# A change to a kernel

A Trainium2 kernel in Tile. Each change is traced through the code before it is run; then its result is given, and at the end why.

## The inputs

From the reference program:

~~~python
D_MODEL = 1024
BATCH = 1
SEQ = 2048
DEPTH = 1
CHUNK = 64
Q_BLOCK = 128
PLE_DIM = 256
D_FF = 4 * D_MODEL
EPS = 1e-6
GLA_HEADS = 4
GLA_DK = D_MODEL // 16
GLA_DV = D_MODEL // 8
GLA_GATE_RANK = 16
GLA_TAU = 16.0
GLA_WIDTH = GLA_HEADS * GLA_DV
MLA_HEADS = 8
MLA_NOPE = 64
MLA_ROPE = 32
MLA_V = 64
MLA_QK = MLA_NOPE + MLA_ROPE
MLA_Q_RANK = 256
MLA_KV_RANK = 128
MLA_WIDTH = MLA_HEADS * MLA_V
ROPE_THETA = 10000.0
D_MIX = GLA_WIDTH + MLA_WIDTH
IN_SPLITS = (GLA_HEADS * GLA_DK, GLA_HEADS * GLA_DK, GLA_WIDTH, GLA_GATE_RANK,
             GLA_WIDTH, MLA_Q_RANK, MLA_KV_RANK, MLA_ROPE)
D_IN = (GLA_HEADS * GLA_DK * 2 + GLA_WIDTH * 2 + GLA_GATE_RANK
        + MLA_Q_RANK + MLA_KV_RANK + MLA_ROPE)
kernel_name = "hymba_gla_mla_hybrid_block"
_drawn_inputs = setup_inputs
def setup_inputs(seed: int = 0) -> dict:
    key = jax.random.key(seed)
    ks = jax.random.split(key, 24)
    f32 = jnp.float32
    def w(k, shape, fan_in):
        return jax.random.normal(k, shape, f32) * (fan_in ** -0.5)
    def gain(k, shape):
        return 1.0 + 0.1 * jax.random.normal(k, shape, f32)
    x = jax.random.normal(ks[0], (BATCH, SEQ, D_MODEL), f32)
    p = jax.random.normal(ks[1], (DEPTH, BATCH, SEQ, PLE_DIM), f32)
    offset = jax.random.randint(ks[2], (BATCH,), 0, 64, dtype=jnp.int32) * CHUNK
    positions = (offset[:, None] + jnp.arange(SEQ, dtype=jnp.int32)[None, :]).astype(jnp.int32)
    return {
        "x": x,
        "p": p,
        "positions": positions,
        "attn_norm": gain(ks[3], (DEPTH, D_MODEL)),
        "w_in": w(ks[4], (DEPTH, D_MODEL, D_IN), D_MODEL),
        "gla_gate_w2": w(ks[5], (DEPTH, GLA_GATE_RANK, GLA_HEADS * GLA_DK), GLA_GATE_RANK),
        "gla_gate_b": 0.1 * jax.random.normal(ks[6], (DEPTH, GLA_HEADS * GLA_DK), f32),
        "gla_out_norm": gain(ks[7], (DEPTH, GLA_DV)),
        "mla_q_norm": gain(ks[8], (DEPTH, MLA_Q_RANK)),
        "mla_w_uq": w(ks[9], (DEPTH, MLA_Q_RANK, MLA_HEADS * MLA_QK), MLA_Q_RANK),
        "mla_kv_norm": gain(ks[10], (DEPTH, MLA_KV_RANK)),
        "mla_w_ukv": w(ks[11], (DEPTH, MLA_KV_RANK, MLA_HEADS * (MLA_NOPE + MLA_V)), MLA_KV_RANK),
        "qk_norm_q": gain(ks[12], (DEPTH, MLA_QK)),
        "qk_norm_k": gain(ks[13], (DEPTH, MLA_QK)),
        "w_out": w(ks[14], (DEPTH, D_MIX, D_MODEL), D_MIX),
        "mlp_norm": gain(ks[15], (DEPTH, D_MODEL)),
        "w_mlp_up": w(ks[16], (DEPTH, D_MODEL, D_FF), D_MODEL),
        "w_mlp_down": w(ks[17], (DEPTH, D_FF, D_MODEL), D_FF),
        "ple_norm": gain(ks[18], (DEPTH, D_MODEL)),
        "w_ple_gate": w(ks[19], (DEPTH, D_MODEL, D_MODEL), D_MODEL),
        "b_ple_gate": 0.1 * jax.random.normal(ks[20], (DEPTH, D_MODEL), f32),
        "w_ple_proj": w(ks[21], (DEPTH, PLE_DIM, D_MODEL), PLE_DIM),
    }
def setup_inputs(seed=0):
    import zlib
    import numpy as np
    out = dict(_drawn_inputs(seed))
    spreads = {}
    factors = {'gla_gate_b': 8.791,
     'mla_q_norm': 8.0,
     'mla_kv_norm': 4.197,
     'qk_norm_q': 7.749,
     'qk_norm_k': 7.59,
     'ple_norm': 17.191,
     'b_ple_gate': 17.477,
     'gla_gate_w2': 3.769,
     'gla_out_norm': 3.813}
    for name, (base, spread) in spreads.items():
        noise = np.random.default_rng([zlib.crc32(name.encode()), seed]).standard_normal(out[name].shape)
        drawn = base * np.exp(spread * noise) if base else spread * noise
        out[name] = __import__('jax').numpy.asarray(drawn.astype(out[name].dtype))
    for name, factor in factors.items():
        out[name] = (out[name] * factor).astype(out[name].dtype)
    return out
~~~

## The kernel

This version passes the check below. Parts that the changes do not touch are left out, as marked.

~~~python
import math
from contextlib import ExitStack
import numpy as np
import concourse.bass as bass
import concourse.tile as tile
from concourse import mybir
from concourse.masks import make_identity
from concourse._compat import with_exitstack
F32 = mybir.dt.float32
F32R = mybir.dt.float32r
BF16 = mybir.dt.bfloat16
I32 = mybir.dt.int32
U8 = mybir.dt.uint8
AF = mybir.ActivationFunctionType
ALU = mybir.AluOpType
AX = mybir.AxisListType
PSUM = bass.MemoryType.PSUM
DRAM = bass.MemoryType.DRAM
P = 128
S = 2048
D = 1024
NT = S // P
BLK = 512
NB = S // BLK
FF = 4096
PLE = 256
EPS = 1e-6
GH, GK, GV = 4, 64, 128
RANK = 16
TAU = 16.0
MH, NOPE, ROPE, MV = 8, 64, 32, 64
QK = NOPE + ROPE
QR, KVR = 256, 128
THETA = 10000.0
O_GQ, O_GK, O_GV, O_LOW, O_GR, O_C = 0, 256, 512, 1024, 1040, 1552
# ... lines 36 to 41 stand in the diff
                qk_norm_k, w_out, mlp_norm, w_mlp_up, w_mlp_down, ple_norm, w_ple_gate,
                b_ple_gate, w_ple_proj, out):
    nc = tc.nc
    V, A, G, T = nc.vector, nc.scalar, nc.gpsimd, nc.tensor
    dma = nc.sync.dma_start
    x, p, out = x[0], p[0, 0], out[0]
    w_in, w_uq, w_ukv, w_o = w_in[0], mla_w_uq[0], mla_w_ukv[0], w_out[0]
    w_up, w_down, w_gate, w_proj = w_mlp_up[0], w_mlp_down[0], w_ple_gate[0], w_ple_proj[0]
    const = ctx.enter_context(tc.tile_pool(name="const", bufs=1))
    small = ctx.enter_context(tc.tile_pool(name="small", bufs=4))
    dram = ctx.enter_context(tc.tile_pool(name="dram", bufs=1, space=DRAM))
# ... lines 53 to 74 stand in the diff
        T.matmul(o, lhsT=a[1], rhs=b[0], start=False, stop=last)
    def rstd_of(ss, n, shape):
        v = small.tile(shape, F32, name="rs_v")
        V.tensor_scalar(out=v, in0=ss, scalar1=1.0 / n, scalar2=EPS, op0=ALU.mult, op1=ALU.add)
        y = small.tile(shape, F32, name="rs_y")
        A.activation(y, v.bitcast(I32), AF.Exp, bias=y0_b, scale=Y0_S)
        for _ in range(3):
            a = small.tile(shape, F32, name="rs_a")
            G.tensor_tensor(out=a, in0=y, in1=y, op=ALU.mult)
            V.scalar_tensor_tensor(out=a, in0=a, scalar=-0.5, in1=v, op0=ALU.mult, op1=ALU.mult)
            r = small.tile(shape, F32, name="rs_y")
# ... lines 86 to 108 stand in the diff
    gn = ca.tile([P, 1], F32, name="gn")
    dma(out=gn, in_=gla_out_norm[0].unsqueeze(1))
    V.tensor_scalar(out=gn, in0=gn, scalar1=0.5, scalar2=None, op0=ALU.mult)
    gcol = []
    for nm, src, sc in (("gcq", qk_norm_q, 1.0 / math.sqrt(QK)), ("gck", qk_norm_k, 1.0)):
        g = ca.tile([QK, 1], F32, name=nm)
        V.memset(g, 1.0)
        dma(out=g[0:NOPE], in_=src[0, 0:NOPE].unsqueeze(1))
# ... lines 117 to 119 left out
    ones_col = ca.tile([P, 1], F32, name="ones_col")
    V.memset(ones_col, 1.0)
    tri = ca.tile([P, P], F32, name="tri")
    V.memset(tri, 1.0 / TAU)
    G.affine_select(out=tri, in_=tri, pattern=[[1, P]], compare_op=ALU.is_ge, fill=0.0,
                    base=0, channel_multiplier=-1)
    eye8 = ca.tile([P, P], U8, name="eye8")
    V.tensor_copy(out=eye8, in_=ident)
    LV = [64, 32, 16, 8, 4, 2, 1]
    masks = {}
    NF = ROPE // 2
    cst = ca.tile([P, NT, 2, NF], F32, name="cst")
    rope_g = []
    for nm, src in (("q", qk_norm_q), ("k", qk_norm_k)):
        gb = ca.tile([P, ROPE], F32, name=f"gb{nm}")
        dma(out=gb, in_=src[0, NOPE:QK].partition_broadcast(P))
        rope_g.append(gb)
    with tc.tile_pool(name="setup", bufs=1, side="right") as su:
        for h in LV:
            m = su.tile([P, 64], F32, name=f"mf{h}")
            V.memset(m, 1.0)
            mv = m.rearrange("p (a i) -> p a i", i=h)
            G.affine_select(out=mv, in_=mv, pattern=[[-2 * h, 64 // h], [0, h]],
# ... lines 143 to 150 stand in the diff
        pos_f = su.tile([NT, P], F32, name="pos_f")
        V.tensor_copy(out=pos_f, in_=pos_i)
        pp = ps_tp()
        T.transpose(pp[:, 0:NT], pos_f, ident[:NT, :NT])
        pos = su.tile([P, NT], F32, name="pos")
        V.tensor_copy(out=pos, in_=pp[:, 0:NT])
# ... lines 157 to 167 left out
        V.tensor_scalar(out=k_t, in0=ang, scalar1=1.0 / TWO_PI, scalar2=MAGIC, op0=ALU.mult, op1=ALU.add)
        V.tensor_scalar(out=k_t, in0=k_t, scalar1=MAGIC, scalar2=None, op0=ALU.subtract)
        red = su.tile([P, NT, NF], F32, name="red")
        V.scalar_tensor_tensor(out=red, in0=k_t, scalar=-C1, in1=ang, op0=ALU.mult, op1=ALU.add)
        V.scalar_tensor_tensor(out=red, in0=k_t, scalar=-C2, in1=red, op0=ALU.mult, op1=ALU.add)
        V.scalar_tensor_tensor(out=red, in0=k_t, scalar=-C3, in1=red, op0=ALU.mult, op1=ALU.add)
        V.tensor_scalar(out=red, in0=red, scalar1=LIM, scalar2=-LIM, op0=ALU.min, op1=ALU.max)
        A.activation(cst[:, :, 1], red, AF.Sin)
        A.activation(red, red, AF.Abs)
        V.tensor_scalar(out=red, in0=red, scalar1=-1.0, scalar2=math.pi / 2, op0=ALU.mult, op1=ALU.add)
        A.activation(cst[:, :, 0], red, AF.Sin)
    pge = ExitStack()
    def rpool(name, bufs, st):
        return st.enter_context(tc.tile_pool(name=name, bufs=bufs, side="right", reuse_waits="tile"))
    xp = rpool("xp", 2, pge)
# ... lines 183 to 185 left out
    ml = rpool("ml", 2, pge)
    def wtiles(srcs):
        res = []
        for k in range(8):
            raw = rawp.tile([P, WW], F32, name="raw")
            o = 0
            for (c0, n_) in srcs:
# ... lines 193 to 218 stand in the diff
            A.activation(dk, dk, AF.Exp)
            G.tensor_tensor(out=dk, in0=gk.rearrange("p g (c t) -> p (g c) t", t=P), in1=dk, op=ALU.mult)
            ps = ps_tp().rearrange("p (a t) -> p a t", t=P)
            for a in range(4):
                T.transpose(ps[:, a], dk[:, a], ident)
            kdT = gw.tile([P, 2, 2, P], F32, name="kdT")
            A.copy(out=kdT.rearrange("p g c t -> p (g c) t"), in_=ps)
            ctx_.update(eb=eb, qe=qe, kdT=kdT, st=st8[u])
# ... lines 227 to 242 stand in the diff
            bv = bt.rearrange("p (a two i) -> p a two i", two=2, i=lv)
            dl = tmp([P, 512], "dl")
            dv = dl.rearrange("p (a two i) -> p a two i", two=2, i=lv)
            ref = bv[:, :, 0, lv - 1:lv].broadcast_to([P, na, lv])
# ... lines 247 to 316 stand in the diff
        wk_ = ml.tile([P, 2, 512], F32R, name="wkv", bufs=1)
        for k in range(2):
# ... lines 319 to 329 stand in the diff
        gt = b * 4 + tt
        ts_ = slice(tt * P, (tt + 1) * P)
        h0 = c * 4
        qn = ml.tile([P, 4, QK], F32, name="qn")
        kn = ml.tile([P, 4, QK], F32, name="kn", bufs=1)
        ssq = ml.tile([P, 2, 4], F32, name="ssq")
        ps = ps_mm()
        for k in range(2):
            mm3(ps[:, :384], (cT[:, 0, k, ts_], cT[:, 1, k, ts_]), (wu[:, 0, k], wu[:, 1, k]), k == 0, k == 1)
        pv = ps[:, :384].rearrange("p (h d) -> p h d", d=QK)
        V.tensor_copy(out=qn, in_=pv)
# ... lines 341 to 347 stand in the diff
        V.tensor_copy(out=kn[:, :, 0:NOPE], in_=pv[:, :, 0:NOPE])
# ... lines 349 to 357 stand in the diff
        V.tensor_tensor(out=kn[:, :, 0:NOPE], in0=kn[:, :, 0:NOPE],
                        in1=rs[:, 4:8].unsqueeze(2).broadcast_to([P, 4, NOPE]), op=ALU.mult)
        V.tensor_tensor(out=kn[:, :, NOPE:], in0=rs[:, 4:8].unsqueeze(2).broadcast_to([P, 4, ROPE]),
                        in1=krr[:, tt].unsqueeze(1).broadcast_to([P, 4, ROPE]), op=ALU.mult)
# ... lines 362 to 364 left out
        V.tensor_tensor(out=qa, in0=qro, in1=rt[0][:, tt].unsqueeze(1).broadcast_to([P, 4, ROPE]), op=ALU.mult)
        V.tensor_tensor(out=qb, in0=qro, in1=rt[1][:, tt].unsqueeze(1).broadcast_to([P, 4, ROPE]), op=ALU.mult)
        V.tensor_tensor(out=qro[:, :, 0:16], in0=qa[:, :, 0:16], in1=qb[:, :, 16:32], op=ALU.subtract)
        V.tensor_tensor(out=qro[:, :, 16:32], in0=qa[:, :, 16:32], in1=qb[:, :, 0:16], op=ALU.add)
        for src, dst, g in ((qn, qd, gcol[0]), (kn, kd, gcol[1])):
            tp = ps_tp().rearrange("p (a t) -> p a t", t=P)
# ... lines 371 to 379 left out
    pend = []
    mla_q = []
    def drain(n=1):
        for _ in range(n):
            if pend:
                pend.pop(0)()
    def drain_mla(n=1):
        for _ in range(n):
            if mla_q:
                mla_q.pop(0)()
    for b in range(NB):
        nT = [nTp.tile([P, 2, 4, BLK], F32R, name=f"nT{i}") for i in range(2)]
        for tt in range(4):
# ... lines 393 to 399 stand in the diff
                    kk = i * 4 + k
                    T.transpose(tp[:, k], n[:, kk * P:(kk + 1) * P], ident)
                ts_ = slice(tt * P, (tt + 1) * P)
                split(nT[i][:, 0, :, ts_], nT[i][:, 1, :, ts_], tp)
        def nst(k, ts_):
            t_ = nT[k // 4]
# ... lines 406 to 408 left out
        for gi, gb in enumerate(rope_g):
            gbv = gb.rearrange("p (a i) -> p a i", a=2).unsqueeze(1).broadcast_to([P, 4, 2, NF])
            for ti in range(2):
                t_ = ml.tile([P, 4, 2, NF], F32, name=f"rt{gi}{ti}", bufs=1)
# ... lines 413 to 418 left out
        lowT = gin.tile([RANK + 1, BLK], F32, name="lowT", bufs=1)
        krr = ml.tile([P, 4, ROPE], F32, name="krr")
        kss = ml.tile([P, 4], F32, name="kss")
        for tt in range(4):
# ... lines 423 to 429 left out
            kr = c[:, QR + RANK + 1:]
            A.copy(out=kr, in_=ps[:, QR + RANK:XW])
            sq = ml.tile([P, QR], BF16, name="csq", bufs=1)
            ss = small.tile([P, 1], F32, name="css")
# ... lines 434 to 441 stand in the diff
            G.tensor_tensor(out=rb, in0=kr, in1=rt[3][:, tt], op=ALU.mult)
            G.tensor_tensor(out=krr[:, tt, 0:16], in0=ra[:, 0:16], in1=rb[:, 16:32], op=ALU.subtract)
            G.tensor_tensor(out=krr[:, tt, 16:32], in0=ra[:, 16:32], in1=rb[:, 0:16], op=ALU.add)
            tp = ps_tp().rearrange("p (a t) -> p a t", t=P)
            for k in range(2):
                T.transpose(tp[:, k], c[:, k * P:(k + 1) * P], ident)
            T.transpose(tp[:RANK + 1, 2], c[:, QR:QR + RANK + 1], ident)
# ... lines 449 to 470 stand in the diff
        gvs = []
        wy = wtiles([(O_C + QR, KVR), (O_GV, 192)])
        for tt in range(4):
            if tt % 2 == 0:
                gvs.append(gin.tile([P, 2, GH * GV], F32, name="gv"))
# ... lines 476 to 478 left out
                mm3(ps[:, :320], nst(k, ts_), wy[k], k == 0, k == 7)
            c = ml.tile([P, KVR], F32, name="ckv")
            A.copy(out=gvs[tt // 2][:, tt % 2, 0:192], in_=ps[:, KVR:320])
            sq = ml.tile([P, QR], BF16, name="csq", bufs=1)
# ... lines 483 to 490 stand in the diff
            drain()
        for c in range(2):
            def load(c=c, box={}):
                box[c] = mla_weights(c)
            box = {}
# ... lines 496 to 499 left out
        for tt in range(4):
# ... lines 501 to 505 left out
            drain()
            drain_mla()
        gss = [gin.tile([P, GH, 256], F32, name="gs") for _ in range(2)]
        for j in range(4):
            if j % 2 == 0:
                wr = wtiles([(O_GR + j * P, 256)])
# ... lines 512 to 521 left out
            drain(2)
            drain_mla()
        gqk = []
        for c0, nm, sc in ((O_GQ, "gq", GK ** -0.5), (O_GK, "gk", 1.0)):
            pair = [gin.tile([P, 2, 256], F32, name=nm) for _ in range(2)]
            wg = wtiles([(c0, 256)])
            for j in range(2):
                ps = ps_mm()
                js = slice(j * P, (j + 1) * P)
# ... lines 531 to 534 left out
                drain(2)
                drain_mla()
            gqk.append(pair)
        drain(len(pend))
        for u in range(2):
            pend += gla_pieces(u, b * BLK + u * 256, gqk[0][u], gqk[1][u], gvs[u], gss[u], bts[u])
    drain_mla(len(mla_q))
    pge.close()
    pat = ExitStack()
# ... lines 544 to 697 stand in the diff
        for i in range(2):
            tp = ps_tp().rearrange("p (a t) -> p a t", t=P)
            for k in range(4):
                kk = i * 4 + k
                T.transpose(tp[:, k], n[:, kk * P:(kk + 1) * P], ident)
            split(dst[:, 0, i * 4:i * 4 + 4, ts_], dst[:, 1, i * 4:i * 4 + 4, ts_], tp)
    for H in range(2):
        t0 = H * 1024
        mix = []
        for c in range(2):
            m = xTp.tile([P, 2, 8, BLK], F32R, name="xT")
            for k in range(8):
                raw = rw.tile([P, 512], F32, name="raw2")
# ... lines 711 to 713 left out
        hts = []
        for tt in range(8):
# ... lines 716 to 729 left out
        for tt in range(8):
# ... lines 731 to 761 left out
        rT = [xTp.tile([P, 2, 8, BLK], F32R, name="xT") for _ in range(2)]
        pT = [ap_.tile([P, 2, 512], F32R, name="a").rearrange("p l (k t) -> p l k t", k=2) for _ in range(4)]
        for tt in range(8):
            pr = wk.tile([P, PLE], F32, name="prow", bufs=2)
            dma(out=pr, in_=p[t0 + tt * P:t0 + (tt + 1) * P, :])
            tp = ps_tp().rearrange("p (a t) -> p a t", t=P)
            for k in range(2):
                T.transpose(tp[:, k], pr[:, k * P:(k + 1) * P], ident)
# ... lines 770 to 779 stand in the diff
                ps = ps_big()
                r_ = rT[tt // 4]
                for k in range(8):
                    mm3(ps[:, 0], (r_[:, 0, k, ts_], r_[:, 1, k, ts_]), (w[k][:, 0], w[k][:, 1]), k == 0, k == 7)
# ... lines 784 to 798 left out
def kernel(**inputs):
# ... lines 800 to 806 left out
    for name in _INS:
        a = _np.ascontiguousarray(inputs[name])
        arrays[f"in_{name}_dram"] = a
        args.append(nc.dram_tensor(f"in_{name}_dram", a.shape, _mybir.dt.from_np(a.dtype), kind="ExternalInput").ap())
    for i, (shape, dtype) in enumerate(_OUTS):
        dt = _mybir.dt.from_np(_np.dtype(dtype))
        args.append(nc.dram_tensor(f"out_{i}_dram", shape, dt, kind="ExternalOutput").ap())
# ... lines 814 to 818 left out
~~~

## The check

Each version is built for the chip and then run in the instruction-level simulator with its race detector on. The run must end, and the outputs must be finite and agree with the reference within bounds. A version can fail by a data race, a semaphore race, a deadlock, NaN or inf, wrong values, a read of memory that it has not written, or a refusal by the build. The simulator fills memory that was never written with NaN and refuses most reads of bytes that still belong to an earlier tile. Tile gives a tile its slot at its first write; tiles of one tag take their slots in the order in which the code first writes them, while other ready work may be reordered; a deadlock over slots is found when the kernel is built.

## Change 1, to the kernel above

~~~diff
--- before.py
+++ after.py
@@ -36,6 +36,7 @@
 CW = QR + KVR + ROPE
 NEG = -1e30
 WW = 320
+VW = 2 * MV + 2
 @with_exitstack
 def hymba_block(ctx, tc, x, p, positions, attn_norm, w_in, gla_gate_w2, gla_gate_b,
                 gla_out_norm, mla_q_norm, mla_w_uq, mla_kv_norm, mla_w_ukv, qk_norm_q,
@@ -53,22 +54,28 @@
     psG = ctx.enter_context(tc.tile_pool(name="psG", bufs=2, space=PSUM))
     def ps_big():
         return psG.tile([P, 2, 512], F32, name="big")
+    def ps_gp():
+        return psG.tile([P, 2, 512], F32, name="big")[:, 0]
     def ps_tp():
         return psG.tile([P, 512], F32, name="tp", bufs=2)
     def ps_mm():
         return psG.tile([P, 512], F32, name="mm", bufs=2)
     qd = dram.tile([MH, QK, 2, S], F32, name="qd")
     kd = dram.tile([MH, QK, 2, S], F32, name="kd")
-    vd = dram.tile([MH, P, NT, 2 * MV], F32, name="vd")
+    vd = dram.tile([MH, P, NT, VW], F32, name="vd")
     mixd = dram.tile([8, P, S], F32, name="mixd")
     ident = const.tile([P, P], F32, name="ident")
     make_identity(nc, ident)
     y0_b = const.tile([P, 1], F32, name="y0_b")
     V.memset(y0_b, 0.5 * math.log(2.0) * (127.0 - 0.0430))
     Y0_S = -0.5 * math.log(2.0) / float(1 << 23)
-    def split(hi, lo, src):
-        A.copy(out=hi, in_=src)
-        V.tensor_tensor(out=lo, in0=src, in1=hi, op=ALU.subtract)
+    def split(hi, lo, src, gain=None):
+        if gain is None:
+            A.copy(out=hi, in_=src)
+            V.tensor_tensor(out=lo, in0=src, in1=hi, op=ALU.subtract)
+        else:
+            A.activation(hi, src, AF.Copy, scale=gain)
+            V.scalar_tensor_tensor(out=lo, in0=src, scalar=gain, in1=hi, op0=ALU.mult, op1=ALU.subtract)
     def mm3(o, a, b, first, last):
         T.matmul(o, lhsT=a[0], rhs=b[0], start=first, stop=False)
         T.matmul(o, lhsT=a[0], rhs=b[1], start=False, stop=False)
@@ -86,23 +93,29 @@
             V.scalar_tensor_tensor(out=r, in0=a, scalar=1.5, in1=y, op0=ALU.add, op1=ALU.mult)
             y = r
         return y
-    def norm_rows(work, xt, gain, inplace=False):
+    def norm_rows(work, xt, gain=None, inplace=False):
         sq = work.tile([P, D], BF16, name="nsq", bufs=1)
         ss = small.tile([P, 1], F32, name="nss")
         A.activation(sq, xt, AF.Square, accum_out=ss)
         r = rstd_of(ss, D, [P, 1])
         n = xt if inplace else work.tile([P, D], F32, name="nrm")
-        V.scalar_tensor_tensor(out=n, in0=xt, scalar=r, in1=gain, op0=ALU.mult, op1=ALU.mult)
+        if gain is None:
+            V.tensor_scalar(out=n, in0=xt, scalar1=r, scalar2=None, op0=ALU.mult)
+        else:
+            V.scalar_tensor_tensor(out=n, in0=xt, scalar=r, in1=gain, op0=ALU.mult, op1=ALU.mult)
         return n
+    def gain_cols(pool, name, vec, n):
+        g = pool.tile([P, n], F32, name=name)
+        for k in range(n):
+            dma(out=g[:, k:k + 1], in_=vec[k * P:(k + 1) * P].unsqueeze(1))
+        return g
     pgl = ExitStack()
     ca = pgl.enter_context(tc.tile_pool(name="ca", bufs=1))
     gin = pgl.enter_context(tc.tile_pool(name="gin", bufs=3))
     gw = pgl.enter_context(tc.tile_pool(name="gw", bufs=1))
-    gain_a = ca.tile([P, D], F32, name="gain_a")
-    dma(out=gain_a, in_=attn_norm[0].partition_broadcast(P))
-    gain_c = ca.tile([P, QR + KVR], F32, name="gain_c")
-    dma(out=gain_c[:, 0:QR], in_=mla_q_norm[0].partition_broadcast(P))
-    dma(out=gain_c[:, QR:], in_=mla_kv_norm[0].partition_broadcast(P))
+    gain_a = gain_cols(ca, "gain_a", attn_norm[0], 8)
+    gain_q = gain_cols(ca, "gain_q", mla_q_norm[0], 2)
+    gain_kv = gain_cols(ca, "gain_kv", mla_kv_norm[0], 1)
     w2 = ca.tile([RANK + 1, GH * GK], F32, name="w2")
     dma(out=w2[0:RANK], in_=gla_gate_w2[0])
     dma(out=w2[RANK:RANK + 1], in_=gla_gate_b)
@@ -143,8 +156,8 @@
                             compare_op=ALU.is_ge, fill=0.0, base=0, channel_multiplier=1)
             G.affine_select(out=mv, in_=mv, pattern=[[2 * h, 64 // h], [0, h]],
                             compare_op=ALU.is_ge, fill=0.0, base=h - 1, channel_multiplier=-1)
-            mm = ca.tile([P, 4, 64], U8, name=f"mk{h}")
-            V.tensor_copy(out=mm, in_=m.unsqueeze(1).broadcast_to([P, 4, 64]))
+            mm = ca.tile([P, 8, 64], U8, name=f"mk{h}")
+            V.tensor_copy(out=mm, in_=m.unsqueeze(1).broadcast_to([P, 8, 64]))
             masks[h] = mm
         pos_i = su.tile([NT, P], I32, name="pos_i")
         dma(out=pos_i, in_=positions[0].rearrange("(a b) -> a b", b=P))
@@ -193,26 +206,35 @@
                 dma(out=raw[:, o:o + n_], in_=w_in[k * P:(k + 1) * P, c0:c0 + n_])
                 o += n_
             w = wp.tile([P, 2, WW], F32R, name="w")
-            split(w[:, 0, :o], w[:, 1, :o], raw[:, :o])
+            split(w[:, 0, :o], w[:, 1, :o], raw[:, :o], gain_a[:, k:k + 1])
             res.append((w[:, 0, :o], w[:, 1, :o]))
         return res
     def tmp(shape, nm):
         return gw.tile(shape, F32, name=nm, tag="tmp", bufs=6)
-    st8 = []
+    st8, xq8, sz = [], [], []
+    for lst, nm, w_ in ((st8, "st", P), (xq8, "xq", 64)):
+        for i in range(2):
+            t_ = ca.tile([P, 4, 2, w_], F32, name=f"{nm}{i}")
+            G.memset(t_, 0.0)
+            lst.append(t_)
     for i in range(2):
-        t_ = ca.tile([P, 2, 4, P], F32, name=f"st{i}")
+        t_ = ca.tile([P, 2, 2, GV], F32, name=f"sz{i}")
         G.memset(t_, 0.0)
-        st8.append(t_)
-    state_box = [gw.tile([P, 2, GV], F32, name="state", bufs=2)]
-    G.memset(state_box[0], 0.0)
+        sz.append(t_)
+    sz_n = [0]
+    hones = ca.tile([P, 2], F32, name="hones")
+    G.memset(hones, 0.0)
+    for j in range(2):
+        G.memset(hones[j * 64:(j + 1) * 64, j:j + 1], 1.0)
+    xq_n = [0]
     def gla_pieces(u, tok0, gq, gk, gv, gs, bt):
         ctx_ = {}
         def setup():
             eb = gw.tile([P, 2, 2, P], F32, name="eb")
             A.activation(eb.rearrange("p g c t -> p (g c t)"), bt, AF.Exp)
-            qe = gw.tile([P, 2, 2, P], F32, name="qe")
-            G.tensor_tensor(out=qe.rearrange("p g c t -> p (g c t)"), in0=gq.rearrange("p g t -> p (g t)"),
-                            in1=eb.rearrange("p g c t -> p (g c t)"), op=ALU.mult)
+            qe = gw.tile([P, 4, P], F32, name="qe")
+            G.tensor_tensor(out=qe, in0=gq.rearrange("p g (c t) -> p (g c) t", t=P),
+                            in1=eb.rearrange("p g c t -> p (g c) t"), op=ALU.mult)
             dk = tmp([P, 4, P], "dk")
             bc = bt.rearrange("p (a t) -> p a t", t=P)
             G.tensor_tensor(out=dk, in0=bc[:, :, P - 1:P].broadcast_to([P, 4, P]), in1=bc, op=ALU.subtract)
@@ -227,16 +249,12 @@
             st = st8[u]
             pr = tmp([P, 2, 256], "pr")
             G.tensor_tensor(out=pr, in0=gq, in1=gk, op=ALU.mult)
-            ps = ps_big()
-            for c in range(2):
-                for g in range(2):
-                    for j in range(2):
-                        js = slice(j * 64, j * 64 + 64)
-                        T.matmul(ps[:, j, c * 2 + g:c * 2 + g + 1], lhsT=pr[js, g, c * P:(c + 1) * P],
-                                 rhs=ones_col[js], start=True, stop=True)
-            for j in range(2):
-                V.copy_predicated(st[:, j], eye8.unsqueeze(1).broadcast_to([P, 4, P]),
-                                  ps[:, j, 0:4].unsqueeze(2).broadcast_to([P, 4, P]))
+            ps = ps_gp()
+            for a in range(4):
+                T.matmul(ps[:, a * 2:a * 2 + 2], lhsT=pr.rearrange("p g (c t) -> p (g c) t", t=P)[:, a],
+                         rhs=hones, start=True, stop=True)
+            V.copy_predicated(st.rearrange("p a j t -> p (a j) t"), eye8.unsqueeze(1).broadcast_to([P, 8, P]),
+                              ps[:, 0:8].unsqueeze(2).broadcast_to([P, 8, P]))
         def level(lv):
             st = ctx_["st"]
             na = 512 // (2 * lv)
@@ -247,70 +265,62 @@
             G.tensor_tensor(out=dv[:, :, 1], in0=bv[:, :, 1], in1=ref, op=ALU.subtract)
             G.tensor_tensor(out=dv[:, :, 0], in0=ref, in1=bv[:, :, 0], op=ALU.subtract)
             A.activation(dl, dl, AF.Exp)
-            xl = tmp([P, 2, 256], "xl")
-            xv = xl.rearrange("p g (a two i) -> p (g a) two i", two=2, i=lv)
             qv = gq.rearrange("p g (a two i) -> p (g a) two i", two=2, i=lv)
             kv_ = gk.rearrange("p g (a two i) -> p (g a) two i", two=2, i=lv)
-            V.tensor_tensor(out=xv[:, :, 1], in0=qv[:, :, 1], in1=dv[:, :, 1], op=ALU.mult)
-            V.tensor_tensor(out=xv[:, :, 0], in0=kv_[:, :, 0], in1=dv[:, :, 0], op=ALU.mult)
-            ps = ps_big()
-            for c in range(2):
-                for g in range(2):
-                    for j in range(2):
-                        js = slice(j * 64, j * 64 + 64)
-                        xc = xl[js, g, c * P:(c + 1) * P]
-                        cg = c * 2 + g
-                        T.matmul(ps[:, j, cg * 64:(cg + 1) * 64].rearrange("p (a i) -> p a i", i=lv), lhsT=xc,
-                                 rhs=xc.rearrange("p (a two i) -> p a two i", two=2, i=lv)[:, :, 1],
-                                 start=True, stop=True)
+            xq = xq8[xq_n[0] % 2]
+            xq_n[0] += 1
+            xv = xq.rearrange("p a j (b i) -> p a j b i", i=lv)
+            n4 = na // 4
+            for j in range(2):
+                js = slice(j * 64, j * 64 + 64)
+                V.tensor_tensor(out=xv[js, :, j], in0=qv[js, :, 1].rearrange("p (a b) i -> p a b i", b=n4),
+                                in1=dv[js, :, 1].rearrange("p (a b) i -> p a b i", b=n4), op=ALU.mult)
+            V.tensor_tensor(out=dv[:, :, 0], in0=kv_[:, :, 0], in1=dv[:, :, 0], op=ALU.mult)
+            ps = ps_gp().rearrange("p (a n) -> p a n", n=P)
+            for a in range(4):
+                T.matmul(ps[:, a], lhsT=dl[:, a * P:(a + 1) * P], rhs=xq[:, a].rearrange("p j n -> p (j n)"),
+                         start=True, stop=True)
             V.copy_predicated(
-                st.rearrange("p j cg (a two i) -> p j (cg a) two i", two=2, i=lv)[:, :, :, 1],
-                masks[lv].rearrange("p cg (a i) -> p (cg a) i", i=lv).unsqueeze(1).broadcast_to(
-                    [P, 2, 256 // lv, lv]),
-                ps[:, :, 0:256].rearrange("p j (a i) -> p j a i", i=lv))
+                st.rearrange("p a j (b two i) -> p (a j b) two i", two=2, i=lv)[:, :, 1],
+                masks[lv].rearrange("p c (b i) -> p (c b) i", i=lv),
+                ps.rearrange("p a (b i) -> p (a b) i", i=lv))
         def chunk(c):
             st, qe, eb, kdT = ctx_["st"], ctx_["qe"], ctx_["eb"], ctx_["kdT"]
-            state = state_box[0]
-            po2 = ps_big()
+            state, new = sz[sz_n[0] % 2], sz[(sz_n[0] + 1) % 2]
+            sz_n[0] += 1
+            po = ps_gp().rearrange("p (g j t) -> p g j t", g=2, j=2)
             for g in range(2):
                 for j in range(2):
                     h = g * 2 + j
-                    T.matmul(po2[:, j, g * P:(g + 1) * P], lhsT=gv[:, c, h * GV:(h + 1) * GV],
-                             rhs=st[:, j, c * 2 + g], start=True, stop=False)
-                for j in range(2):
-                    js = slice(j * 64, j * 64 + 64)
-                    T.matmul(po2[:, j, g * P:(g + 1) * P], lhsT=state[js, g], rhs=qe[js, g, c],
-                             start=False, stop=True)
-            po = po2[:, :, 0:256].rearrange("p j (g t) -> p j g t", g=2)
+                    T.matmul(po[:, g, j], lhsT=gv[:, c, h * GV:(h + 1) * GV],
+                             rhs=st[:, g * 2 + c, j], start=True, stop=False)
+                    T.matmul(po[:, g, j], lhsT=state[:, g, j], rhs=qe[:, g * 2 + c], start=False, stop=True)
             pk = ps_tp().rearrange("p (g v) -> p g v", v=GV)
             for h in range(GH):
                 js = slice((h % 2) * 64, (h % 2) * 64 + 64)
                 T.matmul(pk[js, h // 2], lhsT=kdT[:, h // 2, c, js], rhs=gv[:, c, h * GV:(h + 1) * GV],
                          start=True, stop=True)
-            new = gw.tile([P, 2, GV], F32, name="state", bufs=2)
             for g in range(2):
-                V.scalar_tensor_tensor(out=new[:, g], in0=state[:, g], scalar=eb[:, g, c, P - 1:P],
-                                       in1=pk[:, g], op0=ALU.mult, op1=ALU.add)
-            state_box[0] = new
-            os_ = tmp([P, 2, 2, P], "os")
+                for j in range(2):
+                    js = slice(j * 64, j * 64 + 64)
+                    V.scalar_tensor_tensor(out=new[js, g, j], in0=state[js, g, j], scalar=eb[js, g, c, P - 1:P],
+                                           in1=pk[js, g], op0=ALU.mult, op1=ALU.add)
+            os_ = tmp([P, GH, P], "os")
+            po = po.rearrange("p g j t -> p (g j) t")
             A.activation(os_, po, AF.Square)
-            o1 = tmp([P, 2, 2, P], "o1")
-            cs_ = slice(c * P, (c + 1) * P)
-            V.tensor_tensor(out=o1, in0=po, in1=gs[:, :, cs_].rearrange("p (g j) t -> p j g t", j=2), op=ALU.mult)
+            o1 = tmp([P, GH, P], "o1")
+            V.tensor_tensor(out=o1, in0=po, in1=gs[:, :, c * P:(c + 1) * P], op=ALU.mult)
             pm = ps_tp()
-            for j in range(2):
-                for g in range(2):
-                    T.matmul(pm[:, j * 2 + g:j * 2 + g + 1], lhsT=os_[:, j, g], rhs=ones_col, start=True, stop=True)
+            for h in range(GH):
+                T.matmul(pm[:, h:h + 1], lhsT=os_[:, h], rhs=ones_col, start=True, stop=True)
             r = rstd_of(pm[:, 0:GH], GV, [P, GH])
             pb = ps_tp().rearrange("p (a t) -> p a t", t=P)
             for h in range(GH):
                 T.transpose(pb[:, h], r[:, h:h + 1].broadcast_to([P, P]), ident)
-            of = tmp([P, 2, 2, P], "of")
-            V.scalar_tensor_tensor(out=of.rearrange("p j g t -> p (j g) t"), in0=pb, scalar=gn,
-                                   in1=o1.rearrange("p j g t -> p (j g) t"), op0=ALU.mult, op1=ALU.mult)
+            of = tmp([P, GH, P], "of")
+            V.scalar_tensor_tensor(out=of, in0=pb, scalar=gn, in1=o1, op0=ALU.mult, op1=ALU.mult)
             t0 = tok0 + c * P
-            for j in range(2):
-                dma(out=mixd[j:GH:2, :, t0:t0 + P].rearrange("k p t -> p k t"), in_=of[:, j])
+            dma(out=mixd[0:GH, :, t0:t0 + P].rearrange("k p t -> p k t"), in_=of)
         return [setup] + [lambda l=l: level(l) for l in LV] + [lambda c=c: chunk(c) for c in range(2)]
     def mla_weights(c):
         wu = ml.tile([P, 2, 2, 384], F32R, name="wu", bufs=1)
@@ -319,11 +329,11 @@
             for o, n_ in ((0, 192), (192, 192)):
                 raw = rawp.tile([P, WW], F32, name="raw")
                 dma(out=raw[:, :n_], in_=w_uq[k * P:(k + 1) * P, c * 384 + o:c * 384 + o + n_])
-                split(wu[:, 0, k, o:o + n_], wu[:, 1, k, o:o + n_], raw[:, :n_])
+                split(wu[:, 0, k, o:o + n_], wu[:, 1, k, o:o + n_], raw[:, :n_], gain_q[:, k:k + 1])
         for o in (0, 256):
             raw = rawp.tile([P, WW], F32, name="raw")
             dma(out=raw[:, :256], in_=w_ukv[:, c * 512 + o:c * 512 + o + 256])
-            split(wk_[:, 0, o:o + 256], wk_[:, 1, o:o + 256], raw[:, :256])
+            split(wk_[:, 0, o:o + 256], wk_[:, 1, o:o + 256], raw[:, :256], gain_kv)
         return wu, wk_
     def mla_tile(b, tt, c, wts, cT, krr, kss, rt):
         wu, wk_ = wts
@@ -341,7 +351,8 @@
         sq = ml.tile([P, 4, QK], F32, name="qsq")
         A.activation(sq, pv, AF.Square)
         V.tensor_reduce(out=ssq[:, 0], in_=sq, axis=AX.X, op=ALU.add)
-        vt = ml.tile([P, 4, 2, MV], F32R, name="vt")
+        vt = ml.tile([P, 4, VW], F32R, name="vt")
+        V.memset(vt[:, :, MV:MV + 2].bitcast(F32), 1.0)
         ps = ps_mm()
         mm3(ps, (cT[:, 0, 2, ts_], cT[:, 1, 2, ts_]), (wk_[:, 0], wk_[:, 1]), True, True)
         pv = ps.rearrange("p (h d) -> p h d", d=NOPE + MV)
@@ -349,9 +360,9 @@
         sq = ml.tile([P, 4, QK], F32, name="qsq")
         A.activation(sq[:, :, 0:NOPE], pv[:, :, 0:NOPE], AF.Square)
         V.tensor_reduce(out=ssq[:, 1], in_=sq[:, :, 0:NOPE], axis=AX.X, op=ALU.add)
-        split(vt[:, :, 0], vt[:, :, 1], pv[:, :, NOPE:])
+        split(vt[:, :, 0:MV], vt[:, :, MV + 2:], pv[:, :, NOPE:])
         dma(out=vd[h0:h0 + 4, :, gt].rearrange("h p d -> p h d"),
-            in_=vt.bitcast(F32).rearrange("p h a d -> p h (a d)"))
+            in_=vt.bitcast(F32))
         V.tensor_scalar(out=ssq[:, 1], in0=ssq[:, 1], scalar1=kss[:, tt:tt + 1], scalar2=None, op0=ALU.add)
         rs = rstd_of(ssq.rearrange("p a h -> p (a h)"), QK, [P, 8])
         V.tensor_tensor(out=qn, in0=qn, in1=rs[:, 0:4].unsqueeze(2).broadcast_to([P, 4, QK]), op=ALU.mult)
@@ -393,7 +404,7 @@
             r0 = (b * 4 + tt) * P
             xt = xp.tile([P, D], F32, name="xt")
             dma(out=xt, in_=x[r0:r0 + P, :])
-            n = norm_rows(xp, xt, gain_a, inplace=True)
+            n = norm_rows(xp, xt, inplace=True)
             for i in range(2):
                 tp = ps_tp().rearrange("p (a t) -> p a t", t=P)
                 for k in range(4):
@@ -434,8 +445,7 @@
             A.activation(sq, c[:, 0:QR], AF.Square, accum_out=ss)
             A.activation(sq[:, 0:ROPE], kr, AF.Square, accum_out=kss[:, tt:tt + 1])
             r = rstd_of(ss, QR, [P, 1])
-            V.scalar_tensor_tensor(out=c[:, 0:QR], in0=c[:, 0:QR], scalar=r,
-                                   in1=gain_c[:, 0:QR], op0=ALU.mult, op1=ALU.mult)
+            V.tensor_scalar(out=c[:, 0:QR], in0=c[:, 0:QR], scalar1=r, scalar2=None, op0=ALU.mult)
             ra = small.tile([P, ROPE], F32, name="kra")
             rb = small.tile([P, ROPE], F32, name="krb")
             G.tensor_tensor(out=ra, in0=kr, in1=rt[2][:, tt], op=ALU.mult)
@@ -449,22 +459,22 @@
             split(cT[:, 0, 0:2, ts_], cT[:, 1, 0:2, ts_], tp[:, 0:2])
             V.tensor_copy(out=lowT[:, ts_], in_=tp[:RANK + 1, 2])
             drain(2)
-        ps = ps_big()
-        for c in range(4):
-            T.matmul(ps[:, c // 2, (c % 2) * 256:(c % 2 + 1) * 256], lhsT=lowT[:, c * P:(c + 1) * P],
-                     rhs=w2, start=True, stop=True)
-        la = gin.tile([P, 4, 256], F32, name="la", bufs=1)
-        lav = la.rearrange("p (a c) f -> p a (c f)", a=2)
-        A.activation(lav, ps, AF.Abs)
-        A.activation(lav, lav, AF.Exp, scale=-1.0)
-        A.activation(lav, lav, AF.Ln, bias=ones_col)
-        V.scalar_tensor_tensor(out=lav, in0=ps, scalar=0.0, in1=lav, op0=ALU.min, op1=ALU.subtract)
         bts = []
         for u in range(2):
+            ps = ps_gp()
+            for c in range(2):
+                T.matmul(ps[:, c * 256:(c + 1) * 256], lhsT=lowT[:, (u * 2 + c) * P:(u * 2 + c + 1) * P],
+                         rhs=w2, start=True, stop=True)
+            la = tmp([P, 512], "la")
+            A.activation(la, ps, AF.Abs)
+            A.activation(la, la, AF.Exp, scale=-1.0)
+            A.activation(la, la, AF.Ln, bias=ones_col)
+            V.scalar_tensor_tensor(out=la, in0=ps, scalar=0.0, in1=la, op0=ALU.min, op1=ALU.subtract)
+            la = la.rearrange("p (c f) -> p c f", c=2)
             ps = ps_tp().rearrange("p (g c t) -> p g c t", g=2, c=2)
             for c in range(2):
                 for g in range(2):
-                    T.matmul(ps[:, g, c], lhsT=la[:, u * 2 + c, g * P:(g + 1) * P], rhs=tri, start=True, stop=True)
+                    T.matmul(ps[:, g, c], lhsT=la[:, c, g * P:(g + 1) * P], rhs=tri, start=True, stop=True)
             bt = gin.tile([P, 512], F32, name="bt")
             A.copy(out=bt, in_=ps.rearrange("p g c t -> p (g c t)"))
             bts.append(bt)
@@ -483,8 +493,7 @@
             ss = small.tile([P, 1], F32, name="css")
             A.activation(sq[:, 0:KVR], ps[:, 0:KVR], AF.Square, accum_out=ss)
             r = rstd_of(ss, KVR, [P, 1])
-            V.scalar_tensor_tensor(out=c, in0=ps[:, 0:KVR], scalar=r,
-                                   in1=gain_c[:, QR:], op0=ALU.mult, op1=ALU.mult)
+            V.tensor_scalar(out=c, in0=ps[:, 0:KVR], scalar1=r, scalar2=None, op0=ALU.mult)
             tp = ps_tp().rearrange("p (a t) -> p a t", t=P)
             T.transpose(tp[:, 0], c, ident)
             split(cT[:, 0, 2, ts_], cT[:, 1, 2, ts_], tp[:, 0])
@@ -544,154 +553,161 @@
     ah = rpool("ah", 2, pat)
     aw = rpool("aw", 2, pat)
     def load_head(h):
-        kT = ah.tile([QK, 2, S], F32R, name="kT")
-        vv = ah.tile([P, NT, 2 * MV], F32R, name="vv")
+        kT = ah.tile([QK + 1, 2, S], F32R, name="kT")
+        vv = ah.tile([P, NT, VW], F32R, name="vv")
         for l in range(2):
-            dma(out=kT[:, l].bitcast(F32), in_=kd[h, :, l])
+            dma(out=kT[0:QK, l].bitcast(F32), in_=kd[h, :, l])
+        G.memset(kT[QK:QK + 1, 0].bitcast(F32), 1.0)
         dma(out=vv.bitcast(F32), in_=vd[h])
         return kT, vv
-    def scores(kT, qT, s_, i):
-        n = (i + 1) * P
-        ns = -(-n // 512)
-        if ns == 3:
-            w_ = -(-n // 96) * 32
-            ws = [w_, w_, n - 2 * w_]
-        else:
-            ws = [n // ns] * ns
-        qs = slice(s_ * P, (s_ + 1) * P)
-        nt_ = -(-ns // 2)
-        nm = aw.tile([P, 1], F32, name="nm", bufs=4)
-        mx = aw.tile([P, 2], F32, name="mx", bufs=4) if nt_ > 1 else None
-        res, c0 = [], 0
-        for a in range(nt_):
-            wl = ws[2 * a:2 * a + 2]
+    def shift_pieces(h, jb, kT):
+        qT = ah.tile([QK + 1, 2, BLK], F32R, name="qT", bufs=3)
+        for l in range(2):
+            dma(out=qT[0:QK, l].bitcast(F32), in_=qd[h, :, l, jb * BLK:(jb + 1) * BLK])
+        nm = aw.tile([P, 4], F32, name="nm", bufs=3)
+        seq = []
+        for s_ in range(4):
+            n = (jb * 4 + s_ + 1) * P
+            ns = -(-n // 512)
+            ws = [n // P // ns + (1 if a < n // P % ns else 0) for a in range(ns)]
+            mx = aw.tile([P, 4], F32, name="mx", bufs=4) if ns > 1 else None
+            def strip(s_, a, c0, w_, ns, mx):
+                ps = ps_tp()
+                T.matmul(ps[:, :w_], lhsT=qT[0:QK, 0, s_ * P:(s_ + 1) * P], rhs=kT[0:QK, 0, c0:c0 + w_],
+                         start=True, stop=True)
+                if a == ns - 1:
+                    V.memset(ps[0:64, w_ - 64:w_], NEG)
+                if ns == 1:
+                    V.tensor_reduce(out=nm[:, s_:s_ + 1], in_=ps[:, :w_], axis=AX.X, op=ALU.max, negate=True)
+                else:
+                    V.tensor_reduce(out=mx[:, a:a + 1], in_=ps[:, :w_], axis=AX.X, op=ALU.max)
+                    if a == ns - 1:
+                        V.tensor_reduce(out=nm[:, s_:s_ + 1], in_=mx[:, :ns], axis=AX.X, op=ALU.max, negate=True)
+            c0 = 0
+            for a, w_ in enumerate(ws):
+                seq.append(lambda s_=s_, a=a, c0=c0, w_=w_ * P, ns=ns, mx=mx: strip(s_, a, c0, w_, ns, mx))
+                c0 += w_ * P
+        def row():
+            ps = ps_tp()
+            for s_ in range(4):
+                T.transpose(ps[0:1, s_ * P:(s_ + 1) * P], nm[:, s_:s_ + 1], ident)
+            A.copy(out=qT[QK:QK + 1, 0], in_=ps[0:1])
+        seq.append(row)
+        return qT, seq
+    def attend(h, jb, kT, vv, qT, others):
+        npair = 2 * jb + 2
+        box, phs = {}, {}
+        def sc(pr_):
             ps = ps_big()
-            st0 = c0
-            for e, w_ in enumerate(wl):
-                mm3(ps[:, e, :w_], (qT[:, 0, qs], qT[:, 1, qs]),
-                    (kT[:, 0, c0:c0 + w_], kT[:, 1, c0:c0 + w_]), True, True)
-                c0 += w_
-            if a == nt_ - 1:
-                V.memset(ps[0:64, len(wl) - 1, wl[-1] - 64:wl[-1]], NEG)
-            view = ps[:, :len(wl), :wl[0]]
-            if nt_ == 1:
-                V.tensor_reduce(out=nm, in_=view, axis=AX.XY, op=ALU.max, negate=True)
+            cols = []
+            for e in range(2):
+                kb = pr_ * 2 + e
+                c0 = max(0, kb - 4 * jb) * P
+                ks = slice(kb * P, (kb + 1) * P)
+                o = ps[:, e, c0:]
+                T.matmul(o, lhsT=kT[:, 0, ks], rhs=qT[:, 0, c0:], start=True, stop=False)
+                T.matmul(o, lhsT=kT[0:QK, 0, ks], rhs=qT[0:QK, 1, c0:], start=False, stop=False)
+                T.matmul(o, lhsT=kT[0:QK, 1, ks], rhs=qT[0:QK, 0, c0:], start=False, stop=True)
+                cols.append(c0)
+            pe = aw.tile([P, 2, 512], F32, name="pe", bufs=3)
+            ph = aw.tile([P, 2, 2, 512], F32R, name="ph", bufs=3)
+            if cols[1] == 0:
+                A.activation(pe, ps, AF.Exp)
+                split(ph[:, 0], ph[:, 1], pe)
             else:
-                V.tensor_reduce(out=mx[:, a:a + 1], in_=view, axis=AX.XY, op=ALU.max)
-            res.append((view, st0, sum(wl), len(wl)))
-        if nt_ > 1:
-            V.tensor_reduce(out=nm, in_=mx, axis=AX.X, op=ALU.max, negate=True)
-        return res, nm
-    def softmax(res, nm):
-        pe = aw.tile([P, S], F32, name="pe", bufs=4)
-        ls = aw.tile([P, 2], F32, name="ls", bufs=4)
-        rl = aw.tile([P, 1], F32, name="rl", bufs=4)
-        for a, (view, st0, w_, k) in enumerate(res):
-            A.activation(pe[:, st0:st0 + w_].rearrange("p (k w) -> p k w", k=k), view, AF.Exp, bias=nm,
-                         accum_out=ls[:, a:a + 1])
-        if len(res) > 1:
-            V.tensor_tensor(out=rl, in0=ls[:, 0:1], in1=ls[:, 1:2], op=ALU.add)
-            V.reciprocal(out=rl, in_=rl)
-        else:
-            V.reciprocal(out=rl, in_=ls[:, 0:1])
-        return pe, rl
-    def pv_pieces(h, j, pes, rls, vv):
-        nkb = 2 * j + 2
-        box = {}
-        phs = {}
-        def tr(k0):
-            lastu = k0 == nkb - 2
-            tp = ps_mm() if (k0 // 2) % 3 == 2 else ps_tp()
-            blocks = [(0, k0), (1, k0)] + ([(1, k0 + 1)] if lastu else [(0, k0 + 1), (1, k0 + 1)])
-            for a, (s_, kb) in enumerate(blocks):
-                T.transpose(tp[:, a * P:(a + 1) * P], pes[s_][:, kb * P:(kb + 1) * P], ident)
-            w_ = P * len(blocks)
-            ph = aw.tile([P, 2, 512], F32R, name="ph", bufs=4)
-            with tc.high_priority():
-                split(ph[:, 0, :w_], ph[:, 1, :w_], tp[:, :w_])
-            phs[k0] = ph
-        def pv(k0):
-            lastu = k0 == nkb - 2
-            if k0 == 0:
+                for e in range(2):
+                    c0 = cols[e]
+                    A.activation(pe[:, e, c0:], ps[:, e, c0:], AF.Exp)
+                    G.memset(pe[64:, e, c0:c0 + 64], 0.0)
+                    split(ph[:, 0, e, c0:], ph[:, 1, e, c0:], pe[:, e, c0:])
+            phs[pr_] = (ph, cols)
+        def pv(pr_):
+            if pr_ == 0:
                 box["po"] = ps_mm()
-            po, ph = box["po"], phs[k0]
-            for l in range(2):
-                T.matmul(po[:, 0:256], lhsT=vv[:, k0], rhs=ph[:, l, 0:256],
-                         start=(k0 == 0 and l == 0), stop=False)
-            for l in range(2):
-                if not lastu:
-                    T.matmul(po[:, 0:256], lhsT=vv[:, k0 + 1], rhs=ph[:, l, 256:512], start=False, stop=False)
-                else:
-                    T.matmul(po[:, P:2 * P], lhsT=vv[:, k0 + 1], rhs=ph[:, l, 256:384], start=False, stop=(l == 1))
+            po, (ph, cols) = box["po"], phs.pop(pr_)
+            for e in range(2):
+                kb, c0 = pr_ * 2 + e, cols[e]
+                lastk = kb == 4 * jb + 3
+                T.matmul(po[0:MV + 2, c0:], lhsT=vv[:, kb, 0:MV + 2], rhs=ph[:, 0, e, c0:], start=(kb == 0), stop=False)
+                T.matmul(po[0:MV + 2, c0:], lhsT=vv[:, kb, 0:MV + 2], rhs=ph[:, 1, e, c0:], start=False, stop=False)
+                T.matmul(po[0:MV, c0:], lhsT=vv[:, kb, MV + 2:], rhs=ph[:, 0, e, c0:], start=False, stop=lastk)
         def fin():
             po = box["po"]
-            for s_ in range(2):
-                T.transpose(po[0:64, 256 + s_ * P:256 + (s_ + 1) * P], rls[s_].broadcast_to([P, 64]), ident)
-            oh = aw.tile([64, 256], F32, name="oh")
-            A.copy(out=oh, in_=po[64:128, 0:256])
-            V.tensor_tensor(out=oh, in0=po[0:64, 0:256], in1=oh, op=ALU.add)
-            om = aw.tile([64, 256], F32, name="om")
-            V.tensor_tensor(out=om, in0=po[0:64, 256:512], in1=oh, op=ALU.mult)
+            lr = aw.tile([1, 512], F32, name="lr")
+            A.copy(out=lr, in_=po[MV:MV + 1])
+            ps = ps_tp()
+            for s_ in range(4):
+                T.transpose(ps[:, s_:s_ + 1], lr[:, s_ * P:(s_ + 1) * P], ident[0:1, 0:1])
+            rl = aw.tile([P, 4], F32, name="rl")
+            V.reciprocal(out=rl, in_=ps[:, 0:4])
+            pb = ps_tp()
+            for s_ in range(4):
+                T.transpose(pb[0:MV, s_ * P:(s_ + 1) * P], rl[:, s_:s_ + 1].broadcast_to([P, MV]), ident)
+            rb = aw.tile([MV, 512], F32, name="rb")
+            A.copy(out=rb, in_=pb[0:MV])
+            om = aw.tile([MV, 512], F32, name="om")
+            V.tensor_tensor(out=om, in0=po[0:MV], in1=rb, op=ALU.mult)
             r0 = (h % 2) * 64
-            dma(out=mixd[4 + h // 2, r0:r0 + 64, j * 256:(j + 1) * 256], in_=om)
-        units = list(range(0, nkb, 2))
-        seq = [lambda k=units[0]: tr(k)]
-        for a, k in enumerate(units):
-            if a + 1 < len(units):
-                seq.append(lambda k=units[a + 1]: tr(k))
-            seq.append(lambda k=k: pv(k))
-        seq.append(fin)
-        return seq
-    prev = []
+            dma(out=mixd[4 + h // 2, r0:r0 + 64, jb * BLK:(jb + 1) * BLK], in_=om)
+        def some(k):
+            for _ in range(min(k, len(others))):
+                others.pop(0)()
+        per = -(-len(others) // npair)
+        sc(0)
+        for pr_ in range(npair):
+            if pr_ + 1 < npair:
+                sc(pr_ + 1)
+            some(per)
+            pv(pr_)
+        some(len(others))
+        return fin
+    steps = [(h, jb) for h in range(MH) for jb in range(4)]
     heads = {0: load_head(0)}
-    for h in range(MH):
-        kT, vv = heads.pop(h)
-        for j in range(NT // 2):
-            if j == 2 and h + 1 < MH:
-                heads[h + 1] = load_head(h + 1)
-            qT = ah.tile([QK, 2, 256], F32R, name="qT", bufs=3)
-            for l in range(2):
-                dma(out=qT[:, l].bitcast(F32), in_=qd[h, :, l, j * 256:(j + 1) * 256])
-            pes, rls = [], []
-            half = len(prev) // 2
-            for s_ in range(2):
-                drain(2)
-                sc = scores(kT, qT, s_, 2 * j + s_)
-                for f in (prev[:half], prev[half:])[s_]:
-                    f()
-                pe, rl = softmax(*sc)
-                pes.append(pe)
-                rls.append(rl)
-            prev = pv_pieces(h, j, pes, rls, vv)
-            if pgl is not None and not pend:
-                pgl.close()
-                pgl = None
-                pcl = ctx.enter_context(ExitStack())
-                cc = pcl.enter_context(tc.tile_pool(name="cc", bufs=1, reuse_waits="tile"))
-                rw = pcl.enter_context(tc.tile_pool(name="rw", bufs=4, reuse_waits="tile"))
-                wr_ = pcl.enter_context(tc.tile_pool(name="wr", bufs=12, reuse_waits="tile"))
-    for f in prev:
+    nxt, seq = shift_pieces(0, 0, heads[0][0])
+    for f in seq:
         f()
+    last_fin = None
+    for n_, (h, jb) in enumerate(steps):
+        qT = nxt
+        kT, vv = heads[h]
+        if jb == 0 and h + 1 < MH:
+            heads[h + 1] = load_head(h + 1)
+        others = []
+        if last_fin is not None:
+            others.append(last_fin)
+        if n_ + 1 < len(steps):
+            h2, j2 = steps[n_ + 1]
+            nxt, seq = shift_pieces(h2, j2, heads[h2][0])
+            others += seq
+        drain(4)
+        last_fin = attend(h, jb, kT, vv, qT, others)
+        if pgl is not None and not pend:
+            pgl.close()
+            pgl = None
+            pcl = ctx.enter_context(ExitStack())
+            cc = pcl.enter_context(tc.tile_pool(name="cc", bufs=1, reuse_waits="tile"))
+            rw = pcl.enter_context(tc.tile_pool(name="rw", bufs=4, reuse_waits="tile"))
+            wr_ = pcl.enter_context(tc.tile_pool(name="wr", bufs=12, reuse_waits="tile"))
+    last_fin()
     pat.close()
     pcr = ctx.enter_context(ExitStack())
     gain_m = cc.tile([P, D], F32, name="gain_m")
     dma(out=gain_m, in_=mlp_norm[0].partition_broadcast(P))
-    gain_p = cc.tile([P, D], F32, name="gain_p")
-    dma(out=gain_p, in_=ple_norm[0].partition_broadcast(P))
+    gain_p = gain_cols(cc, "gain_p", ple_norm[0], 8)
     bias_p = cc.tile([P, D], F32, name="bias_p")
     dma(out=bias_p, in_=b_ple_gate[0].partition_broadcast(P))
     xTp = rpool("xTp", 2, pcr)
     hp = rpool("hp", 8, pcr)
     ap_ = rpool("ap", 5, pcr)
     wk = rpool("wk", 1, pcr)
-    def wtile2(src, shape=None):
+    def wtile2(src, shape=None, gain=None):
         raw = rw.tile([P, 512], F32, name="raw2")
         if shape:
             dma(out=raw.rearrange("p (k f) -> p k f", k=shape), in_=src)
         else:
             dma(out=raw, in_=src)
         t_ = wr_.tile([P, 2, 512], F32R, name="w2_")
-        split(t_[:, 0], t_[:, 1], raw)
+        split(t_[:, 0], t_[:, 1], raw, gain)
         return t_.rearrange("p l (k f) -> p l k f", k=shape) if shape else t_
     def rows_T(ht, gain, dst, ts_):
         n = norm_rows(wk, ht, gain)
@@ -770,10 +786,10 @@
             ts_ = slice((tt % 2) * P, (tt % 2 + 1) * P)
             split(pT[tt // 2][:, 0, :, ts_], pT[tt // 2][:, 1, :, ts_], tp[:, 0:2])
         for tt in range(8):
-            rows_T(hts[tt], gain_p, rT[tt // 4], slice((tt % 4) * P, (tt % 4 + 1) * P))
+            rows_T(hts[tt], None, rT[tt // 4], slice((tt % 4) * P, (tt % 4 + 1) * P))
         for nh in range(2):
             ns = slice(nh * 512, (nh + 1) * 512)
-            w = [wtile2(w_gate[k * P:(k + 1) * P, ns]) for k in range(8)]
+            w = [wtile2(w_gate[k * P:(k + 1) * P, ns], gain=gain_p[:, k:k + 1]) for k in range(8)]
             wj = [wtile2(w_proj[k * P:(k + 1) * P, ns]) for k in range(2)]
             for tt in range(8):
                 ts_ = slice((tt % 4) * P, (tt % 4 + 1) * P)
~~~

### Trace

1. The hunks in order.
- `VW = 130`; `ps_gp()` is bank 0 of a "big" PSUM tile; `vd` becomes `[8,128,16,130]`.
- `split` and `norm_rows` take an optional gain; `gain_cols` loads gains as `[P,n]` columns.
- Masks become `[P,8,64]` U8.
- `st8`, `xq8`, `sz`, `hones` are new persistent tiles in `ca`.
- GLA `setup`, diagonal, `level`, `chunk` are re-laid out as `(g c) j`.
- MLA weights take the gains; `vt` is `[P,4,130]` with ones in columns 64:66.
- `la` moves to tag "tmp", one per `u`.
- Attention: `kT`, `qT` grow to 97 partitions; `shift_pieces`, `attend`; tags "big", "tp", "mm".
- Final phase: `gain_p` is folded into `w_gate`.

2. Gains. `wtiles` holds rows `k*128..` of `w_in` on partitions, and `gain_a[:, k]` holds `attn_norm[k*128+p]`, so the rows match. `hi = raw*g` and `lo = raw*g - hi`. `gain_q` (2 columns against the k loop of `w_uq`), `gain_kv` (1 column, 128 rows) and `gain_p` match in the same way. Every printed use of `gain_c` is removed. The [128,1] column DMAs name each element once.

3. `level`. Do the levels read unwritten `xq`? `G.memset(t_, 0.0)` clears all of it. Each level then writes `xv[js,:,j]`: for lv=64, na=4, n4=1; for lv=1, na=256, n4=64. Both fill 64 columns. The other half stays zero, so contracting `dl` over 128 partitions keeps the two heads apart.
The odd columns of `dl` still hold exp values and give wrong rows. The first select keeps p ≥ 2h·a and the second keeps p ≤ 2h·a+h-1, which are the even halves only, so those rows are dropped. `ps[:, a]` fills 4×128 = 512 columns, one bank. The predicated copy has 512/lv × lv elements on all three operands. Both SBUF inputs of each multiply start at the same `js`.

4. `chunk`. Groups `po[:, g, j]` share one bank, but each closes before the next `start=True`. The Trainium skill, PSUM — Partial Sum Buffer, states that such a start clears bits and not data, so finished groups survive. `sz` alternates: c=0 reads sz0 and writes sz1, c=1 does the reverse. Only `new[js,g,j]` is written, and the off halves keep their memset zero. `st[:, g*2+c, j]` and `qe[:, g*2+c]` follow the `(g c)` order. Head h = 2g+j lands in `mixd[h]`. `la` is released once the `tri` matmuls have read it, so tag "tmp" (6 slots) gains a short-lived tile.

5. `vt`. Columns 0:64 hold hi, 64:66 the memset ones, and 66:130 lo. All 130 are written before the DMA to `vd`.

6. Who writes `kT` and `qT` before the first read? `dma` fills `kT[0:96, l]` and `G.memset` fills `kT[96:97, 0]`, starting at partition 96. `kT[96,1]` is never written, but plane 1 is read only as `kT[0:QK, 1, ks]`. `qT[96,0]` is written by `row()`. For step 0 the sequence runs in `for f in seq: f()`, and for later steps `some(len(others))` finishes it within the previous `attend`. `qT[96,1]` is unwritten and read only through `qT[0:QK, 1, c0:]`, so no unwritten byte is read.

7. Strips. jb=0, s_=0: n=128, ns=1, ws=[1]. jb=1, s_=0: n=640, ns=2, ws=[3,2]. jb=3, s_=3: n=2048, ns=4, ws=[4,4,4,4], with `mx[:, :4]` all written. The memset of `NEG` on `ps[0:64, w_-64:w_]` removes the last 64 keys for the first 64 queries. So `nm` is the negated maximum over allowed keys only.

8. `sc` on the diagonal. For jb=0, pr_=0: cols=[0,128], so the else branch runs. For jb=1: pr_=0,1 are full blocks with cols [0,0]; pr_=2 gives [0,128] and pr_=3 gives [256,384]. The memset `pe[64:, e, c0:c0+64]` covers keys 64..127 against queries 0..63 of the diagonal block, which is the correct region.
The order matters: `A.activation(pe[:, e, c0:], ps[:, e, c0:], AF.Exp)` runs over the masked region before `G.memset` clears it. There the argument is the score minus a maximum that left those keys out. Can it pass 88.7, where fp32 exp overflows?

9. Size of the scores. After the norm, q and k components have rms near 1. The gains are about 7.749 and 7.59, and the product is 58.8. The printed scale is `1/sqrt(96)`; lines 117 to 119, which complete `gcol`, are left out. A sum of 96 products over sqrt(96) has a standard deviation near 58.8.
For h=0, jb=0, kb=0, queries 0..63 see 64 keys. Their maximum is about 2.4σ ≈ 141, with a spread near 0.45σ. Overflow needs a masked score 1.5σ above that maximum. For a row maximum at 2.4σ the chance per key is about 5e-5; at 1.8σ it is 5e-4. The average is near 2e-4.
One head has 64×64 = 4096 such pairs in block 0, about 0.8 overflows, and eight heads give about 6 or 7. Block 1 (192 allowed keys, maximum near 2.75σ) adds about one more. An inf in `pe` is therefore very likely, first in the early heads at jb=0.

10. Does the inf travel on? The memset overwrites exactly those elements, and Tile orders it after the activation and before `split` reads `pe`. The outputs of `split`, and hence `po`, stay finite. The inf exists as the result of the Exp itself, in `pe`, on the way. The removed code masked PSUM with `NEG` before its Exp and never produced one. How the simulator treats a non-finite intermediate, the Trainium skill does not say.

11. `pv`. kb=0 has c0=0 and `start=True` over `po[0:66, 0:512]`, and the later matmuls accumulate on sub-columns. Row 64 sums hi and lo of the probabilities. The lo part of V adds into `po[0:64]`. A rounded shift cancels between numerator and denominator. The allowed maximum gives exp near 0, about 1, so `reciprocal` sees a sum near 1 or more.

12. Slots. "mm" has 2: the old `po` lives until `last_fin`, which is first in `others` and runs in `some(per)` before `pv(0)` takes the new one. "big" has 2: `ps` is freed by its Exp. "tp" has 2: in `fin`, `ps` is read by the reciprocal before `pb` is needed. `kT` has 2: head h+1's load takes head h-1's slot, whose readers all precede it in code. `qT` and `ph` have 3 slots with 2 live. PSUM stays at 4+2+2 = 8 banks.

13. SBUF. `ca` loses 5632 B of gains and gains 1792 (masks), 4096 (`xq8`) and 4096 (`sz`). `gin` loses 4096 and `gw` 2048. `pe` plus `ph` goes from 32768+16384 to 12288+24576. The full total cannot be formed from the printed lines.

14. Weighing. No race, slot cycle or unwritten read turned up in the printed lines. A refusal of the F32R operands on 97 partitions, or of the 66-column outputs, remains possible but rests on no printed rule. One fault that follows from the code is the unmasked Exp of step 8. It depends on data and not on schedule, and these inputs make it very likely. If only the final outputs are judged, the memset hides it. The forecast is an inf on the way, in `pe`.

Verdict before the run: it produces NaN or inf (chance of passing: 33 in 100).

### Result

The version produced NaN or inf.

~~~text
NonfiniteError: dt.float32@big_9610_set:[[1024, 128], [1, 512]]_acted has 1 nonfinite elements, 0.00152587890625%
~~~

## Why change 1 failed

Another version passed the same check. Against the failing version:

~~~diff
--- before.py
+++ after.py
@@ -617,8 +617,8 @@
             else:
                 for e in range(2):
                     c0 = cols[e]
+                    V.memset(ps[64:, e, c0:c0 + 64], NEG)
                     A.activation(pe[:, e, c0:], ps[:, e, c0:], AF.Exp)
-                    G.memset(pe[64:, e, c0:c0 + 64], 0.0)
                     split(ph[:, 0, e, c0:], ph[:, 1, e, c0:], pe[:, e, c0:])
             phs[pr_] = (ph, cols)
         def pv(pr_):
@@ -628,9 +628,10 @@
             for e in range(2):
                 kb, c0 = pr_ * 2 + e, cols[e]
                 lastk = kb == 4 * jb + 3
-                T.matmul(po[0:MV + 2, c0:], lhsT=vv[:, kb, 0:MV + 2], rhs=ph[:, 0, e, c0:], start=(kb == 0), stop=False)
-                T.matmul(po[0:MV + 2, c0:], lhsT=vv[:, kb, 0:MV + 2], rhs=ph[:, 1, e, c0:], start=False, stop=False)
-                T.matmul(po[0:MV, c0:], lhsT=vv[:, kb, MV + 2:], rhs=ph[:, 0, e, c0:], start=False, stop=lastk)
+                ops = [(slice(0, MV + 2), 0), (slice(MV + 2, VW), 0), (slice(0, MV + 2), 1)]
+                for n_, (vs, l) in enumerate(ops):
+                    T.matmul(po[0:vs.stop - vs.start, c0:], lhsT=vv[:, kb, vs], rhs=ph[:, l, e, c0:],
+                             start=(kb == 0 and n_ == 0), stop=(lastk and n_ == 2))
         def fin():
             po = box["po"]
             lr = aw.tile([1, 512], F32, name="lr")
~~~

In the diagonal branch of `sc`, `A.activation(pe[:, e, c0:], ps[:, e, c0:], AF.Exp)` covers all 128 keys, and `G.memset(pe[64:, e, c0:c0 + 64], 0.0)` clears the masked corner only afterwards. The shift `nm` excludes that corner, because `strip` writes `NEG` there before the max. A masked score minus the shift can therefore be positive.

With gains 7.749 × 7.59 = 58.8, scores spread about 58.8, and fp32 exp overflows above 88.7, about 1.5 spreads over the row maximum.

The message names a "big" tile read as 128 × 512 elements; 1 of 65536 is 0.0015%. The full-block branch reads 1024 columns, so an Exp of this shape is e=0, c0=0, kb = 4·jb. `A.activation(la, ps, AF.Abs)` and the Square in `chunk` also read 512 columns of a "big" tile, but the passing version leaves them as they are. That version alters only the corner before this Exp, which places the element in the corner; the message itself gives neither position nor head.

The deciding rule comes from the message: a non-finite activation result stops the run, even if it is overwritten later. The earlier kernel wrote `NEG` into PSUM before its Exp.

The repair does the same with `V.memset(ps[64:, e, c0:c0 + 64], NEG)`, so exp yields 0 there and the overflow no longer arises: a cure. Its other hunk reorders the `pv` matmuls, which read `ph` after the Exp. By the code, the memset replaced the inf before `split` read `pe`, so only the checker objects (chip not run).

The trace in hindsight. One detail is false: step 1 calls `st8` new, but the earlier kernel already kept it in `ca`, and the change only re-lays it out. Nothing in the verdict rests on that. Step 8 decided it by noting that Exp runs over the masked corner before the memset, against a maximum that left those keys out. Step 9 showed overflow was likely; its scale rested on the left-out lines that complete `gcol`, and its counts are estimates.

The result settles step 10's doubt: the simulator stops on a non-finite activation result. It also settles step 14's: the build accepted the 97-partition F32R operands and the 66-column outputs. The message fits kb = 4·jb but does not confirm step 9's "first in the early heads at jb=0".

To carry over. When a change moves an attention mask from before the Exp to after it, check whether the subtracted maximum covers the masked scores. If it does not, compare the score spread under the input gains with the fp32 exp limit of 88.7, since the simulator refuses a non-finite activation result even when it is overwritten next.
